# A change to a kernel

A Trainium2 kernel in raw Bass. Each change is traced through the code before it is run; then its result is given, and at the end why.

## The inputs

From the reference program:

~~~python
D_MODEL = 1024
BATCH = 1
SEQ = 256
DEPTH = 1
FOURIER_GROUPS = 4
FOURIER_GROUP_DIM = 128
D_FOURIER = FOURIER_GROUPS * FOURIER_GROUP_DIM
D_CONV = D_MODEL
CONV_WIDTH = 3
N_BRANCHES = 2
D_IN_PROJ = D_FOURIER + 3 * D_CONV + N_BRANCHES * D_MODEL
N_EXPERTS = 16
EC_CAPACITY = 2
D_EXPERT = 2048
N_MOD = 6
RMS_EPS = 1e-6
PLE_DIM = 256
HEAD_DIM = 64
DIFF_HEADS = 4
DIFF_QK = 2 * HEAD_DIM
DIFF_V = 2 * HEAD_DIM
DIFF_WIDTH = DIFF_HEADS * DIFF_V
DIL_HEADS = 8
DIL_WIDTH = DIL_HEADS * HEAD_DIM
DIL_PATTERNS = ((128, 1), (512, 4), (2048, 16))
MIX_WIDTH = DIFF_WIDTH + DIL_WIDTH
Q_BLOCK = 128
NORM_EPS = 1e-6
MASK_VALUE = -1e30
IN_SPLIT_SIZES = (
    DIFF_HEADS * DIFF_QK,
    DIFF_HEADS * DIFF_QK,
    DIFF_WIDTH,
    DIL_WIDTH,
    DIL_WIDTH,
    DIL_WIDTH,
    MIX_WIDTH,
)
IN_WIDTH = sum(IN_SPLIT_SIZES)
IN_SPLIT_IDX = tuple(int(v) for v in np.cumsum(IN_SPLIT_SIZES)[:-1])
_drawn_inputs = setup_inputs
def setup_inputs(seed=0):
    out = dict(first_inputs(seed))
    for name, value in second_inputs(seed + 1).items():
        if name != "x":
            out[name + "_2"] = value
    return out
def setup_inputs(seed=0):
    import zlib
    import numpy as np
    out = dict(_drawn_inputs(seed))
    spreads = {}
    factors = {'b_ada': 2.724,
     'g_norm_mix': 6.513,
     'b_gate': 8.0,
     'g_norm_moe': 8.0,
     'b_router': 8.0,
     'g_final': 2.761,
     'mix_norm_g_2': 4.783,
     'diff_q_norm_g_2': 8.0,
     'diff_k_norm_g_2': 8.0,
     'lambda_q1_2': 4.313,
     'lambda_k1_2': 3.138,
     'lambda_k2_2': 2.794,
     'diff_sub_norm_g_2': 8.0,
     'dil_q_norm_g_2': 8.0,
     'dil_k_norm_g_2': 8.0,
     'ple_norm_g_2': 8.0}
    for name, (base, spread) in spreads.items():
        noise = np.random.default_rng([zlib.crc32(name.encode()), seed]).standard_normal(out[name].shape)
        drawn = base * np.exp(spread * noise) if base else spread * noise
        out[name] = __import__('jax').numpy.asarray(drawn.astype(out[name].dtype))
    for name, factor in factors.items():
        out[name] = (out[name] * factor).astype(out[name].dtype)
    return out
~~~

## The kernel

This version passes the check below. Parts that the changes do not touch are left out, as marked.

~~~python
from contextlib import ExitStack
import numpy as np
import concourse.bass as bass
from concourse import mybir
F32 = mybir.dt.float32
F32R = mybir.dt.float32r
ALU = mybir.AluOpType
ACT = mybir.ActivationFunctionType
AX = mybir.AxisListType
P = 128
SEQ, D = 256, 1024
TT = SEQ // P
KD = D // P
BANK = 512
DF = 512
FG = DF // P
NE, CAP, DE = 16, 32, 2048
SLOT = 2048
RING = 16
EPS = 1e-6
UNPICKED = 1000.0
LAM_INIT = 0.2
DH = 64
SCALE = DH ** -0.5
ADA0, WIN, ADA1, ADA2, WF, WCO, WO = 8, 22, 8, 8, 2, 4, 4
HALF = BANK // 2
# ... lines 27 to 32 stand in the diff
C_C, C_GMIX, C_GMOE, C_MIX2, C_PLE, C_BADA, C_BGATE, C_CONV = 0, 8, 16, 24, 32, 40, 88, 104
Q_SHIFT_M, Q_SCALE_M, Q_GATE_M, Q_SHIFT_F, Q_SCALE_F, Q_GATE_F = 0, 8, 16, 24, 32, 40
def shape_constants():
    s = np.arange(SEQ)
    a = 2 * np.pi * np.outer(s, s) / SEQ
    dft_seq = np.concatenate([np.cos(a), np.sin(a)], 1) / np.sqrt(SEQ)
# ... lines 39 to 41 left out
    before = (g[:, None] < g[None, :]).astype(np.float32)
    slots = np.broadcast_to(np.arange(CAP) - UNPICKED, (P, CAP))
    small = np.concatenate([np.eye(P), before, slots], 1)
# ... lines 45 to 54 left out
HEAD_UNITS = [("fourier_in", 2), ("v0", 2), ("seq01", 0), ("c0", 2), ("seq23", 0), ("v1", 2),
# ... lines 56 to 73 left out
MIX_BANK = ((0, 2), (1, 3), (4, 5), (6, 7))
TURN_BANK = ((0, 0), (1, 1), (2, 2), (3, 0))
X_MIXED = 2 * WO
def build(nc, t, out):
    ctx = ExitStack()
    with ctx:
        def sem(name):
            return ctx.enter_context(nc.semaphore(name))
        BASE = 16512
        ring = nc.alloc_sbuf_tensor_at("ring", [P, RING, SLOT], F32, offset=BASE)
        ring_r = [nc.alloc_sbuf_tensor_at(f"ring_r{p}", [P, SLOT], F32R, offset=BASE + p * SLOT * 4) for p in range(RING)]
        psum = ctx.enter_context(nc.psum_tensor("psum", [P, 8, BANK], F32))
# ... lines 86 to 92 left out
        def shaped(ap, **dims):
            names = list(dims)
            return ap.rearrange(f"p ({' '.join(names)}) -> p {' '.join(names)}", **dims)
        x = shaped(own(TT * D), t=TT, d=D)
        xr_at = top[0]
        xr_flat = own(TT * D)
        xr = shaped(xr_flat, t=TT, d=D)
# ... lines 100 to 103 left out
        ident, before, slot_no = small[:, 0:P], small[:, P:2 * P], small[:, 2 * P:2 * P + CAP]
# ... lines 105 to 115 left out
        lam_in = shaped(own(4 * DH), v=4, d=DH)
# ... lines 117 to 123 left out
        gm_row, gf_row = cat_flat[:, 0:D], cat_flat[:, D:2 * D]
        cat = shaped(cat_flat, t=TT, d=D)
        gfin = own(D)
        stage = top[0]
        def area(at, n):
            assert stage + at + n <= SIZE, stage + at + n - SIZE
            return arena[:, stage + at:stage + at + n]
        def arena_at(at):
            return BASE + (RING * SLOT + at) * 4
        def parts(name, at, k):
            a = nc.alloc_sbuf_tensor_at(name, [P, k * SEQ], F32R, offset=arena_at(at))
            return shaped(a[:], k=k, s=SEQ)
        ht_hi, ht_lo = parts("ht_hi", ht_at, KD), parts("ht_lo", stage + 7688, KD)
        c_rep = shaped(area(0, 256), k=KD, r=32)
        dftg = area(256, 256)
        vt = shaped(area(512, 1024), k=4, s=SEQ)
        cv = shaped(area(1536, 4 * 258), k=4, s=258)
        conv = shaped(area(2568, 1024), k=4, s=SEQ)
        st_hi, st_lo = parts("st_hi", stage + 3592, KD), parts("st_lo", xr_at, KD)
        norm_tmp = shaped(area(3592, 2048), k=KD, s=SEQ)
        ga = shaped(area(5640, 2048), k=KD, s=SEQ)
        gb = [vt, conv]
        vec1, vec2, sig_c = area(3592, P), area(9736, P), area(3848, KD)
        mod_rows = [area(5640, BANK), area(1536, BANK), area(2048, BANK)]
        dfts = shaped(gfin, t=TT, n=2 * SEQ)
# ... lines 149 to 157 stand in the diff
        gw_cur = [shaped(area(8200 + 256 * h, 256), t=TT, r=4, s=CAP) for h in range(2)]
        gwt = shaped(area(8712, 256), t=TT, m=P)
        act_t = shaped(area(8968, BANK), c=4, m=P)
        pick_cur = [shaped(area(9480 + 64 * h, 64), t=TT, s=CAP) for h in range(2)]
        wr = shaped(area(9736, P), k=KD, e=NE)
        wr_scaled = shaped(area(9864, P), k=KD, e=NE)
        br, base = area(9992, NE), area(10008, NE)
# ... lines 165 to 168 left out
        quarter_sum = shaped(head_flat[:, 16:24], i=WO, t=TT)
        zero = nc.alloc_sbuf_tensor_at("zero", [P, BANK], mybir.dt.bfloat16, offset=arena_at(cat_at))[:]
        left_t = gm_row[:, 256:512]
        p_rows = shaped(gm_row[:, 512:1024], t=TT, c=SEQ)
        pick = shaped(ht_flat[:, 0:1024], t=TT, e=NE, s=CAP)
# ... lines 174 to 184 left out
        scores = [shaped(f, h=8, s=SEQ) for f in (xr_flat, s0_flat)]
# ... lines 186 to 188 left out
        pp = shaped(area(4096, 2048), t=TT, d=D)
        sqt = shaped(area(6144, 1024), t=TT, c=512)
        sgz = shaped(gfin, k=4, s=SEQ)
        pt = shaped(cat_flat[:, 0:2 * SEQ], c=2, s=SEQ)
        scale_row = cat_flat[:, 2 * SEQ:3 * SEQ]
        gt = shaped(s0_flat, t=TT, d=D)
        def bank(b, **dims):
            return shaped(psum[:, b, :], **dims) if dims else psum[:, b, :]
        x_loaded, tables_loaded, vec_loaded, lam_loaded = (sem(n) for n in ("x_loaded", "tables_loaded", "vec_loaded", "lam_loaded"))
        c_loaded, c_turned = sem("c_loaded"), sem("c_turned")
        first_hi, first_lo = sem("first_half_hi"), sem("first_half_lo")
        gain_loaded, gain_turned, gain_ready = sem("gain_loaded"), sem("gain_turned"), sem("gain_ready")
# ... lines 201 to 206 stand in the diff
        vec_turned, vec_ready = sem("vec_turned"), sem("vec_ready")
        sig_c_ready, c_ready = sem("sig_c_ready"), sem("c_ready")
        mod_rows_ready, mod_turned, mod_ready = sem("mod_rows_ready"), sem("mod_turned"), sem("mod_ready")
        gate_row_done, gate_row_ready = sem("gate_row_done"), sem("gate_row_ready")
        squared, mean_ready, root_ready, scale_ready, xr_ready = (sem(n) for n in ("squared", "mean_ready", "root_ready", "scale_ready", "xr_ready"))
        norm_turned = sem("norm_turned")
        norm_spread, norm_hi, norm_lo = sem("norm_spread"), sem("norm_hi"), sem("norm_lo")
        fm_hi_ready, st_hi_ready, st_ready, z_hi_ready, z_ready = (sem(n) for n in ("fm_hi_ready", "st_hi_ready", "st_ready", "z_hi_ready", "z_ready"))
        x_ready, zero_ready = sem("x_ready"), sem("zero_ready")
        shift_ready, base_done, base_ready = sem("shift_ready"), sem("base_done"), sem("base_ready")
        mix_done, x_turned, xt_act, xt_dve = (sem(n) for n in ("mix_done", "x_turned", "xt_act", "xt_dve"))
        slot_ready, taken = sem("slot_ready"), sem("taken")
# ... lines 219 to 226 left out
        scaled, cur_ready, gw_turned, gwt_ready = sem("scaled"), sem("cur_ready"), sem("gw_turned"), sem("gwt_ready")
        sig_ready, gated, act_ready, act_turned, act_t_ready = (sem(n) for n in ("sig_ready", "gated", "act_ready", "act_turned", "act_t_ready"))
        y_ready, scattered = sem("y_ready"), sem("scattered")
# ... lines 230 to 239 left out
        def columns(w, n, first=0):
# ... lines 241 to 259 left out
        assert len(head_stream) == HEAD_SLOTS
        tail_stream = []
        for name, _ in TAIL_UNITS:
            if name == "pp0":
                first_slot["w_pp"] = first_slot["pp1"] = FIRST_TAIL + len(tail_stream)
                tail_stream.append(rows_of(t["w_ple_proj_2"][0], (0, D), 0, 2))
# ... lines 266 to 269 left out
        tail_stream += [rows_of(t["w_out_2"][0], (0, D), 2 * i, 2) for i in range(4)]
        first_slot["w_gate"] = FIRST_TAIL + len(tail_stream)
        tail_stream += columns(t["w_ple_gate_2"][0], 4)
        def place(s):
            if s < HEAD_SLOTS:
# ... lines 275 to 281 stand in the diff
        def head_position(s):
            return (s - HEAD_SLOTS) % HEAD_RING
        def head_loads(p):
            return len([s for s in range(HEAD_SLOTS) if head_position(s) == p])
        def slot_in(s, **dims):
            return shaped(ring[:, place(s)[0], :], **dims)
        def arrived(eng, s):
            p, n = place(s)
            eng.wait_ge(loaded[p], 16 * n)
        head_split = [s for name, n in HEAD_UNITS if n for s in range(first_slot[name], first_slot[name] + n)]
        head_split += range(first_slot["w_o"], HEAD_SLOTS)
        tail_split = [s for s in range(FIRST_TAIL, FIRST_TAIL + len(tail_stream)) if s != first_slot["w_pp"]]
        split_no = {s: n for n, s in enumerate(head_split + tail_split)}
        part_place = {s: HEAD_RING + n % HEAD_PARTS for n, s in enumerate(head_split)}
# ... lines 296 to 322 left out
        def await_bank(eng, tag, u, j):
            s, n = ready_at[tag, u, j]
            eng.wait_ge(s, n)
# ... lines 326 to 333 left out
        head_u = {name: u for u, (name, _) in enumerate(HEAD_UNITS)}
# ... lines 335 to 343 left out
        def _(sp):
            for s, src in enumerate(head_stream):
                if s == X_AFTER:
                    sp.dma_start(x, t["x"][0].rearrange("(t p) d -> p t d", p=P)).then_inc(x_loaded, 16)
                if s == first_slot["v0"]:
                    sp.dma_start(dfts, t["dft_seq"].rearrange("(t p) n -> p t n", p=P)).then_inc(dft_loaded, 16)
                    sp.dma_start(dftg, t["dft_group"]).then_inc(dft_loaded, 16)
# ... lines 351 to 369 stand in the diff
                sp.dma_start(slot_in(s, k=src.shape[1], n=src.shape[2]), src).then_inc(loaded[place(s)[0]], 16)
            for c in range(4):
                sp.wait_ge(out_ready, TT * (c + 1))
                cols = slice(c * HALF, (c + 1) * HALF)
                sp.dma_start(out[0, :, cols].rearrange("(t p) d -> p t d", p=P), x[:, :, cols]).then_inc(stored, 16)
            sp.wait_ge(stored, 16 * 4)
        @block.gpsimd
        def _(pool):
# ... lines 378 to 383 left out
            pool.dma_start(vec2[4:5, :], t["diff_sub_norm_g_2"]).then_inc(gain_loaded, 16)
            pool.dma_start(vec2[5:5 + KD, :], t["g_final"].rearrange("(k p) -> k p", p=P)).then_inc(gain_loaded, 16)
            for n, name in enumerate(("lambda_q1_2", "lambda_k1_2", "lambda_q2_2", "lambda_k2_2")):
                pool.dma_start(lam_in[:, n, :], t[name][0].partition_broadcast(P)).then_inc(lam_loaded, 16)
            pool.wait_ge(gain_turned, 1)
# ... lines 389 to 396 stand in the diff
            pool.wait_ge(x_ready, X_MIXED)
            nc.gpsimd.memset(zero, 0.0).then_inc(zero_ready, 1)
            pool.dma_start(p_rows, t["p_2"][0, 0].rearrange("(t p) c -> p t c", p=P)).then_inc(side_loaded, 16)
            def take_pick(e, h):
                nc.gpsimd.tensor_copy(pick_cur[h], pick_flat[:, :, bass.ds(e * CAP, CAP)]).then_inc(taken, 1)
            def take_weigh(e, h):
                for tt in range(TT):
                    src = weigh_flat[:, tt, bass.ds(e * CAP, CAP)].unsqueeze(1).broadcast_to([P, 4, CAP])
                    nc.gpsimd.tensor_copy(gw_cur[h][:, tt], src).then_inc(taken, 1)
            pool.wait_ge(pick_ready, 6)
# ... lines 407 to 412 stand in the diff
                    take_pick(2 * i + (2 + h), h)
                    take_weigh(2 * i + (2 + h), h)
            pool.wait_ge(gw_turned, NE - 1)
            take_pick(NE - 1, 0)
            take_weigh(NE - 1, 0)
            for s in pool_split:
                pool.wait_ge(hi_ready, split_no[s] + 1)
                nc.gpsimd.tensor_tensor(ring_r[place(s)[0]][:], ring[:, place(s)[0], :], ring_r[part_place[s]][:].bitcast(F32),
                                        ALU.subtract).then_inc(lo_pool_ready, 1)
                if s == pool_split[0]:
                    pool.wait_ge(lo_pool_ready, 1)
                    pool.wait_ge(slot_used, FIRST_TAIL)
# ... lines 425 to 428 left out
                    pool.wait_ge(slot_used, first_slot["q_diff"] + 1)
                    pool.dma_start(bias, t["bias"].rearrange("(t p) h s -> p t h s", p=P)).then_inc(bias_loaded, 16)
        @block.tensor
        def _(pe):
            mm = nc.tensor.matmul
            def end_first(ins):
                ins.then_inc(first_ready, 1)
            def end_second(ins, slots):
                if slots:
                    ins.then_inc(slot_used, slots)
# ... lines 439 to 452 left out
            def transposed_product(s, u, act_parts):
                for j in range(2):
# ... lines 455 to 459 left out
                    last.then_inc(slot_used, 1)
            def columns_rows(s, to, act_parts, await_k=None, before_last=None):
# ... lines 462 to 470 left out
                last.then_inc(slot_used, 1)
# ... lines 472 to 479 left out
            def turn_norm(n, banks):
                if n == 0:
                    pe.wait_ge(xr_ready, 2)
                for q in range(4):
                    if n >= 3 and q % 2 == 0:
                        pe.wait_ge(x_ready, X_MIXED + (2 if n == 3 else 8) + q)
                    for c in range(2):
                        for tt in range(TT):
                            to = bank(banks[q], c=2, t=TT, m=P)[:, c, tt, :]
                            cols = slice((2 * q + c) * P, (2 * q + c + 1) * P)
# ... lines 490 to 567 left out
            for g, b, first in ((0, 1, 0), (1, 2, 2)):
                for n in range(2):
                    r = 32 * (first + n)
                    mm(bank(4 + 2 * g + n), ones[r:r + 1, :], mod_rows[b][r:r + 1, :], start=True, stop=True,
                       tile_position=(r, 0)).then_inc(gate_row_done, 1)
# ... lines 573 to 597 left out
            pe.wait_ge(z_ready, 2)
            mix_product(0, 0, early)
            mix_product(1, 0, early)
            pe.wait_ge(z_ready, 4)
# ... lines 602 to 609 left out
            mm(psum[:, 7, 0:NE], ones, shift_sum, start=True, stop=True).then_inc(base_done, 1)
            mix_product(2, 0, range(KD))
            mix_product(2, 1, range(KD))
            pe.wait_ge(x_ready, 4)
# ... lines 614 to 616 left out
            pe.wait_ge(x_ready, 6)
# ... lines 618 to 624 left out
            pe.wait_ge(x_ready, 7)
# ... lines 626 to 629 left out
            pe.wait_ge(x_ready, 8)
# ... lines 631 to 640 left out
            for b in range(4):
                mm(bank(4 + b), zero[:, 0:P], zero, start=True, stop=True)
            pe.wait_ge(mask_ready, 1)
            for tt in range(TT):
                last = nc.tensor.transpose(psum[:, 0, tt * NE:(tt + 1) * NE], left_t[0:NE, tt * P:(tt + 1) * P], ident[0:NE, 0:NE])
            last.then_inc(mask_turned, 1)
            pe.wait_ge(sel_ready, 1)
            mm(psum[:, 3, 0:NE], before, sel[:, 0, :], start=True, stop=True)
            mm(psum[:, 3, NE:2 * NE], ones, sel[:, 0, :], start=True, stop=False)
            mm(psum[:, 3, NE:2 * NE], before, sel[:, 1, :], start=False, stop=True).then_inc(slots_done, 1)
            def gather(h):
                for k in range(KD):
                    for tt in range(TT):
                        last = mm(bank(2)[:, k * CAP:(k + 1) * CAP], x[:, tt, k * P:(k + 1) * P], pick_cur[h][:, tt, :],
                                  start=(tt == 0), stop=(tt == 1))
# ... lines 656 to 705 stand in the diff
                    last = nc.tensor.transpose(bank(3, c=2, t=TT, m=P)[:, c, tt, :], p_rows[:, tt, c * P:(c + 1) * P], ident)
            last.then_inc(pt_turned, 1)
            turn_norm(3, SCATTER_BANKS)
            def score_product(a):
                kind = ("diff", "dil")[a // 2]
                await_read(pe, tfree, tail_u["turn_q_" + kind])
# ... lines 712 to 715 left out
                for j in range(4):
                    for c in range(2):
                        last = mm(bank(4 + j, c=2, s=SEQ)[:, c, :], q[:, j, c, (a % 2) * P:(a % 2 + 1) * P], k[:, j, :], start=True, stop=True)
                    last.then_inc(scores_done, 1)
            def out_product(first):
                for i in (first, first + 1):
# ... lines 722 to 729 left out
                    last.then_inc(slot_used, 1)
# ... lines 731 to 825 left out
        def _(act):
            f = nc.scalar.activation
            count = [0]
            def link(ins):
                count[0] += 1
                ins.then_inc(act_chain, 1)
                act.wait_ge(act_chain, count[0])
# ... lines 833 to 845 left out
            def half_squares(n, tt):
                cols = slice(n * BANK, (n + 1) * BANK)
# ... lines 848 to 851 left out
            def split_ahead(slots):
                for s in slots:
# ... lines 854 to 856 left out
                    f(ring_r[part_place[s]][:], ring[:, place(s)[0], :], ACT.Copy).then_inc(hi_ready, 1)
# ... lines 858 to 865 left out
            f(sig_c, psum[:, 7, 0:KD], ACT.Sigmoid).then_inc(sig_c_ready, 1)
            squares(0, lambda tt: act.wait_ge(x_loaded, 16))
            roots(0)
            def modulation_rows(b, from_bank):
                act.wait_ge(slot_used, first_slot[f"ada{b}_{KD - 1}"] + 1)
# ... lines 871 to 873 left out
            first, half = ring[:, place(s)[0], :], SLOT // 2
            arrived(act, s)
            f(ring_r[part_place[s]][:, 0:half], first[:, 0:half], ACT.Copy).then_inc(first_hi, 1)
            act.wait_ge(mod_ready, 1)
            for q in range(4):
                act.wait_ge(norm_spread, q + 1)
                f(ht_hi[:, 2 * q:2 * q + 2, :], norm_tmp[:, 2 * q:2 * q + 2, :], ACT.Copy).then_inc(norm_hi, 1)
                if q == 0:
                    f(ring_r[part_place[s]][:, half:], first[:, half:], ACT.Copy).then_inc(hi_ready, 1)
            split_ahead([first_slot["fourier_in"] + 1])
            for u, (name, _) in enumerate(HEAD_UNITS):
# ... lines 885 to 889 left out
                if name == "fourier_in":
                    await_bank(act, "head", u, 0)
                    f(u_rows[:, 0, :], bank(b), ACT.Copy).then_inc(free[b], 1)
                elif name in ("v0", "v1"):
                    await_bank(act, "head", u, 0)
                    f(vt[:, 0:2, :], bank(b, c=2, s=SEQ), ACT.Copy).then_inc(free[b], 1)
                elif name in ("seq01", "seq23"):
                    await_bank(act, "head", u, 0)
                    f(ab[:, 2 * (name == "seq23"), :], bank(b), ACT.Copy).then_inc(free[b], 1)
                elif name == "group":
                    for j in range(2):
                        await_bank(act, "head", u, j)
# ... lines 902 to 912 left out
                elif name[:2] in ("ga", "gb"):
                    if name == "gb0":
                        await_read(act, free, head_u["c1"])
                    elif name == "gb1":
                        act.wait_ge(st_ready, 4)
                    for j in range(2):
                        await_bank(act, "head", u, j)
# ... lines 920 to 923 left out
                            ins = f(gate, bank(b + j, c=2, s=SEQ)[:, c, :], ACT.Sigmoid, bias=col[:, at:at + 1])
                        ins.then_inc(free[b + j], 1)
            split_ahead([first_slot["w_o"] + 2, first_slot["w_o"] + 3])
            load_root()
            def quarter_squares(i):
# ... lines 929 to 935 stand in the diff
                f(xt[:, 2 * c:2 * c + 2, :], bank(TURN_BANK[i][0], c=2, s=SEQ), ACT.Copy).then_inc(xt_act, 1)
            quarter_squares(0)
            quarter_squares(1)
            keep_turned(0)
            keep_turned(1)
# ... lines 941 to 949 left out
            with act.Fori(0, NE // 2) as i:
                for h in range(2):
                    act.wait_ge(slot_used, 2 * EXPERT_SLOTS * i + (HEAD_SLOTS + h * EXPERT_SLOTS + 8))
                    f(sig_a, bank(0), ACT.Sigmoid).then_inc(sig_ready, 1)
                    act.wait_ge(gw_turned, 2 * i + (h + 1))
                    f(gwt, bank(3, t=4, m=P)[:, 0:TT, :], ACT.Copy).then_inc(gwt_ready, 1)
                    act.wait_ge(act_turned, 2 * i + (h + 1))
                    f(act_t, bank(0, c=4, m=P), ACT.Copy).then_inc(act_t_ready, 1)
# ... lines 958 to 962 left out
            squares(2, lambda tt: act.wait_ge(x_ready, X_MIXED + 4))
            squares(3, lambda tt: act.wait_ge(x_ready, X_MIXED + 4 + tt + 1), xg, shaped(wt_flat, t=TT, d=D))
# ... lines 965 to 972 left out
            for u, (name, _) in enumerate(TAIL_UNITS):
                b = 2 * (u % 2)
                split_ahead(tail_ahead.get(u, ()))
                if name in ("q_diff", "k_diff", "q_dil", "k_dil"):
                    i = ("q_diff", "k_diff", "q_dil", "k_dil").index(name)
                    act.wait_ge(row_scale_ready, 1)
                    for tt in range(TT):
                        await_bank(act, "tail", u, tt)
# ... lines 981 to 983 left out
                        f(sqt[:, tt, :], bank(b + tt), ACT.Square, scale=r).then_inc(qk_squared, 1)
# ... lines 985 to 987 left out
                elif name.startswith("turn_q"):
                    i = int(name == "turn_q_dil")
                    act.wait_ge(memset_done, 7)
                    await_bank(act, "tail", u, 0)
# ... lines 992 to 995 left out
                elif name.startswith("turn_k"):
                    i = int(name == "turn_k_dil")
                    await_bank(act, "tail", u, 0)
                    f(kt[i][:, 0:2, :], bank(b, c=2, s=SEQ), ACT.Copy, scale=gain[:, 2 * i + 1:2 * i + 2]).then_inc(tfree[b], 1)
                elif name in ("v_diff", "v_dil"):
                    at = 512 * (name == "v_dil")
                    await_bank(act, "tail", u, 0)
                    f(v[:, 0, at:at + 512], bank(b), ACT.Copy, scale=stat[:, 3, 3, 0:1]).then_inc(tfree[b], 1)
                elif name == "scale_row":
                    await_bank(act, "tail", u, 0)
# ... lines 1006 to 1052 left out
        def _(dve):
            count = [0]
            V = nc.vector
            def link(ins):
                count[0] += 1
                ins.then_inc(dve_chain, 1)
                dve.wait_ge(dve_chain, count[0])
# ... lines 1060 to 1082 left out
            def split_norm(banks, scale, at):
                for q in range(4):
                    dve.wait_ge(norm_hi, at + q + 1)
                    for c in range(2):
                        k = 2 * q + c
                        ins = V.scalar_tensor_tensor(ht_lo[:, k, :], bank(banks[q], c=2, s=SEQ)[:, c, :], scale[:, k:k + 1],
                                                     ht_hi[:, k, :].bitcast(F32), ALU.mult, ALU.subtract)
                    ins.then_inc(norm_lo, 1)
            def modulation_columns(b, from_bank):
                dve.wait_ge(mod_turned, b + 1)
                src = bank(from_bank, c=4, g=4, r=32)[:, :, :, 0].rearrange("p c g -> p g c")
# ... lines 1094 to 1124 left out
            first, first_r, half = ring[:, place(s)[0], :], ring_r[part_place[s]], SLOT // 2
# ... lines 1126 to 1138 left out
            for u, (name, _) in enumerate(HEAD_UNITS):
# ... lines 1140 to 1149 left out
                    V.tensor_copy(ab[:, 2 * (name == "seq23") + 1, :], bank(b + 1)).then_inc(free[b + 1], 1)
# ... lines 1151 to 1154 left out
                elif name in ("c0", "c1"):
                    await_read(dve, free, head_u["v" + name[1]])
                    dve.wait_ge(memset_done, 3)
                    for j in range(2):
                        await_bank(dve, "head", u, j)
# ... lines 1160 to 1162 left out
                    for tap in range(3):
                        for c in range(4):
                            w = C_CONV + tap * KD + 4 * int(name[1]) + c
                            src = cv[:, c, tap:tap + SEQ]
                            if tap == 0:
                                ins = V.tensor_scalar(conv[:, c, :], src, col[:, w:w + 1], None, ALU.mult)
                            else:
                                ins = V.scalar_tensor_tensor(conv[:, c, :], src, col[:, w:w + 1], conv[:, c, :], ALU.mult, ALU.add)
                        link(ins)
                elif name in ("b0", "b1"):
                    for j in range(2):
                        await_bank(dve, "head", u, j)
# ... lines 1175 to 1180 left out
                elif name in ("ya0", "ya1"):
                    await_read(dve, free, head_u["ga" + name[2]])
                    for j in range(2):
                        await_bank(dve, "head", u, j)
                        k = 4 * int(name[2]) + 2 * j
                        V.tensor_tensor(ga[:, k:k + 2, :], bank(b + j, c=2, s=SEQ), ga[:, k:k + 2, :], ALU.mult).then_inc(free[b + j], 1)
                elif name in ("yb0", "yb1"):
                    await_read(dve, free, head_u["gb" + name[2]])
                    await_read(dve, free, head_u["ya" + name[2]])
                    for j in range(2):
                        await_bank(dve, "head", u, j)
# ... lines 1192 to 1194 left out
                        V.tensor_tensor(ga[:, k:k + 2, :], ga[:, k:k + 2, :], gate, ALU.add).then_inc(free[b + j], 1)
# ... lines 1196 to 1199 left out
                    if name == "yb0":
                        modulation_columns(1, 6)
                        modulation_columns(2, 7)
                        V.scalar_tensor_tensor(mod_a[:, KD:2 * KD], mod_t[:, Q_SCALE_F:Q_SCALE_F + KD], 1.0, col[:, C_GMOE:C_GMOE + KD],
                                               ALU.add, ALU.mult).then_inc(mod_ready, 1)
            split_ahead([first_slot["w_o"] + 2, first_slot["w_o"] + 3])
            dve.wait_ge(lam_loaded, 64)
            for n in range(2):
                link(V.tensor_tensor(lam_in[:, 2 * n, :], lam_in[:, 2 * n, :], lam_in[:, 2 * n + 1, :], ALU.mult))
                V.tensor_reduce(lam_s[:, n:n + 1], lam_in[:, 2 * n, :], AX.X, ALU.add).then_inc(lam_sums, 1)
            dve.wait_ge(gate_bias_loaded, 32)
            for g, row in ((0, gm_row), (1, gf_row)):
                for n in range(2):
                    dve.wait_ge(gate_row_done, 2 * g + n + 1)
                    cols = slice(n * BANK, (n + 1) * BANK)
                    V.tensor_tensor(row[:, cols], bank(4 + 2 * g + n), row[:, cols], ALU.add).then_inc(gate_row_ready, 1)
# ... lines 1216 to 1220 left out
            link(V.tensor_tensor(wr_shift, wr, spread(mod_t[:, Q_SHIFT_F:Q_SHIFT_F + KD]), ALU.mult))
            V.tensor_reduce(shift_sum, wr_shift.rearrange("p k e -> p e k"), AX.X, ALU.add).then_inc(shift_ready, 1)
            def mix_quarter(i, tt):
                c = WO_COLUMNS[i]
                cols = slice(c * HALF, (c + 1) * HALF)
                if tt:
# ... lines 1227 to 1235 stand in the diff
            for i in range(2):
                for tt in range(TT):
                    mix_quarter(i, tt)
            dve.wait_ge(base_done, 1)
            V.tensor_tensor(base, psum[:, 7, 0:NE], br, ALU.add).then_inc(base_ready, 1)
# ... lines 1241 to 1249 left out
            for tt in range(TT):
                ins = V.scalar_tensor_tensor(logit[:, tt, :], psum[:, 4 + tt, 0:NE], stat[:, 1, 3, tt:tt + 1], base, ALU.mult, ALU.add)
# ... lines 1252 to 1272 left out
            def gathered_rows(h, n):
                dve.wait_ge(gathered, n)
                spread = lambda at: at.unsqueeze(2).broadcast_to([P, KD, CAP])
                V.tensor_tensor(cur[h], bank(2)[:, 0:KD * CAP].rearrange("p (k s) -> p k s", k=KD), spread(mod_a[:, KD:2 * KD]), ALU.mult).then_inc(scaled, 1)
                dve.wait_ge(scaled, n)
                V.tensor_tensor(cur[h], cur[h], spread(mod_t[:, Q_SHIFT_F:Q_SHIFT_F + KD]), ALU.add).then_inc(cur_ready, 1)
            gathered_rows(0, 1)
            for tt in range(TT):
                V.tensor_tensor(pick[:, tt], slot_of[:, tt, :].unsqueeze(2).broadcast_to([P, NE, CAP]),
                                slot_no.unsqueeze(1).broadcast_to([P, NE, CAP]), ALU.is_equal).then_inc(pick_ready, 1)
            dve.wait_ge(prob_ready, 1)
            dve.wait_ge(pick_ready, 2)
            for tt in range(TT):
                V.tensor_tensor(weigh[:, tt], pick[:, tt], prob[:, tt, :].unsqueeze(2).broadcast_to([P, NE, CAP]), ALU.mult).then_inc(pick_ready, 1)
# ... lines 1287 to 1290 left out
            with dve.Fori(0, NE // 2) as i:
                for h in range(2):
# ... lines 1293 to 1296 left out
                    dve.wait_ge(slot_used, 2 * EXPERT_SLOTS * i + (HEAD_SLOTS + h * EXPERT_SLOTS + 16))
                    V.tensor_tensor(act_h, bank(1), sig_a, ALU.mult).then_inc(act_ready, 1)
                    dve.wait_ge(slot_used, 2 * EXPERT_SLOTS * i + (HEAD_SLOTS + (h + 1) * EXPERT_SLOTS))
                    for n in range(2):
                        V.tensor_tensor(y[:, n, :], bank(2 + n), gf_row[:, n * BANK:(n + 1) * BANK], ALU.mult).then_inc(y_ready, 1)
            split_ahead([first_slot["q_diff"]])
            dve.wait_ge(scattered, NE)
            for n in range(2):
                for tt in range(TT):
                    cols = slice(n * BANK, (n + 1) * BANK)
# ... lines 1307 to 1313 left out
            first = stat[:, 2, 3, :]
# ... lines 1315 to 1351 left out
            def diff_weights(a):
# ... lines 1353 to 1359 left out
                for hh in range(4):
                    ins = V.scalar_tensor_tensor(s[:, 2 * hh, :], s[:, 2 * hh + 1, :], soft[:, a, 3, 2 * hh + 1:2 * hh + 2], s[:, 2 * hh, :],
                                                 ALU.mult, ALU.add)
                ins.then_inc(w_ready, 1)
            for u, (name, _) in enumerate(TAIL_UNITS):
# ... lines 1365 to 1421 left out
                elif name.startswith("turn_cat"):
                    i = int(name[-1])
                    dve.wait_ge(z_gated, 2 * i + 2)
                    for j in range(2):
                        await_bank(dve, "tail", u, j)
                        k = 4 * i + 2 * j
                        if i == 0:
                            ins = V.scalar_tensor_tensor(szt[:, k:k + 2, :], bank(b + j, c=2, s=SEQ), sub_gain, szt[:, k:k + 2, :], ALU.mult, ALU.mult)
                        else:
                            ins = V.tensor_tensor(szt[:, k:k + 2, :], bank(b + j, c=2, s=SEQ), szt[:, k:k + 2, :], ALU.mult)
# ... lines 1432 to 1443 left out
            for n in range(2):
                for tt in range(TT):
                    cols = slice(n * BANK, (n + 1) * BANK)
# ... lines 1447 to 1451 left out
            for c in range(4):
                cols = slice(c * HALF, (c + 1) * HALF)
# ... lines 1454 to 1482 left out
~~~

## The check

Each version is built for the chip and then run in the instruction-level simulator with its race detector on. The run must end, and the outputs must be finite and agree with the reference within bounds. A version can fail by a data race, a semaphore race, a deadlock, NaN or inf, wrong values, a read of memory that it has not written, or a refusal by the build. The simulator fills memory that was never written with NaN and refuses most reads of bytes that still belong to an earlier tile.

## Change 1, to the kernel above

~~~diff
--- before.py
+++ after.py
@@ -27,6 +27,7 @@
 HEAD_SLOTS = ADA0 + WIN + ADA1 + ADA2 + WF + WCO + WO
 EXPERT_SLOTS = 24
 HEAD_PARTS, HEAD_RING = 4, RING - 4
+EXTRA = 4
 TAIL_ROOM, TAIL_PARTS = 8, 3
 TAIL_RING = RING - TAIL_ROOM - TAIL_PARTS
 FIRST_TAIL = HEAD_SLOTS + NE * EXPERT_SLOTS
@@ -149,9 +150,11 @@
         u_rows = shaped(gm_row, t=TT, d=DF)
         ab = shaped(xr_flat, g=FG, s=2 * SEQ)
         fm_lo, fm_hi = parts("fm_lo", cat_at, FG), parts("fm_hi", cat_at + D, FG)
-        mix_tmp = shaped(area(1536, 4 * HALF), j=4, c=HALF)
+        mix_tmp = area(7424, HALF)
         diag_r = shaped(area(7168, 2 * P), t=TT, m=P)
-        xt = shaped(area(3592, KD * SEQ), k=KD, s=SEQ)
+        extra = nc.alloc_sbuf_tensor_at("extra", [P, EXTRA, SLOT], F32, offset=arena_at(stage - D))
+        squares_out = area(7168, HALF)
+        xt = shaped(xr_flat, k=KD, s=SEQ)
         sig_a, act_h = xr_flat[:, 0:BANK], xr_flat[:, BANK:2 * BANK]
         y = shaped(xr_flat[:, 2 * BANK:4 * BANK], n=2, c=BANK)
         cur = [shaped(area(7688 + 256 * h, 256), k=KD, s=CAP) for h in range(2)]
@@ -201,6 +204,7 @@
         dft_loaded, side_loaded, bias_loaded = (sem(n) for n in ("dft_loaded", "side_loaded", "bias_loaded"))
         router_loaded, gate_bias_loaded = sem("router_loaded"), sem("gate_bias_loaded")
         loaded = [sem(f"slot{p}_loaded") for p in range(RING)]
+        extra_loaded = [sem(f"extra{e}_loaded") for e in range(EXTRA)]
         slot_used = sem("slot_used")
         memset_done = sem("memset_done")
         hi_ready, lo_ready, lo_pool_ready = sem("hi_ready"), sem("lo_ready"), sem("lo_pool_ready")
@@ -275,7 +279,7 @@
                 return head_position(s), s // HEAD_RING + 1
             e = s - HEAD_SLOTS
             if s < FIRST_TAIL:
-                return e % RING, head_loads(e % RING) + e // RING + 1
+                return e % RING, head_loads(e % RING) + e // RING + (1 if e % RING >= EXTRA else 0)
             n = s - FIRST_TAIL
             p = RING - TAIL_RING + n % TAIL_RING
             return p, head_loads(p) + NE * EXPERT_SLOTS // RING + n // TAIL_RING + 1
@@ -351,19 +355,34 @@
                 if s >= HEAD_RING:
                     sp.wait_ge(slot_used, s - HEAD_RING + 1)
                 sp.dma_start(slot_in(s, k=src.shape[1], n=src.shape[2]), src).then_inc(loaded[place(s)[0]], 16)
-            with sp.Fori(0, NE // 2) as i:
-                for h in range(2):
-                    for j in range(EXPERT_SLOTS):
-                        s = HEAD_SLOTS + h * EXPERT_SLOTS + j
-                        w = t[("w_gate_e", "w_up_e", "w_down_e")[j // 8]][0]
-                        w = w[bass.ds(2 * i + h, 1)]
-                        if j < 16:
-                            src = w[:, (j % 8) * P:(j % 8 + 1) * P, :].rearrange("e (k p) n -> p (e k) n", p=P)
-                        else:
-                            src = w[:, (j - 16) * 2 * P:(j - 15) * 2 * P, :].rearrange("e (k p) n -> p (e k) n", p=P)
-                        before = HEAD_RING if s < HEAD_SLOTS + HEAD_RING else RING
-                        sp.wait_ge(slot_used, 2 * EXPERT_SLOTS * i + (s - before + 1))
-                        sp.dma_start(slot_in(s, k=src.shape[1], n=src.shape[2]), src).then_inc(loaded[place(s)[0]], 16)
+            def expert_source(i, e):
+                h, j = divmod(e, EXPERT_SLOTS)
+                w = t[("w_gate_e", "w_up_e", "w_down_e")[j // 8]][0]
+                w = w[bass.ds(2 * i + h, 1)]
+                if j < 16:
+                    return w[:, (j % 8) * P:(j % 8 + 1) * P, :].rearrange("e (k p) n -> p (e k) n", p=P)
+                return w[:, (j - 16) * 2 * P:(j - 15) * 2 * P, :].rearrange("e (k p) n -> p (e k) n", p=P)
+            def load_expert(i, e):
+                src = expert_source(i, e)
+                s = HEAD_SLOTS + e
+                sp.dma_start(slot_in(s, k=src.shape[1], n=src.shape[2]), src).then_inc(loaded[place(s)[0]], 16)
+            for e in [*range(RING, RING + EXTRA), *range(EXTRA, 8)]:
+                sp.wait_ge(slot_used, HEAD_SLOTS - HEAD_RING + e % RING + 1)
+                load_expert(0, e)
+            sp.wait_ge(z_ready, 4)
+            for e in range(EXTRA):
+                src = expert_source(0, e)
+                sp.dma_start(shaped(extra[:, e, :], k=src.shape[1], n=src.shape[2]), src).then_inc(extra_loaded[e], 16)
+            for e in range(8, RING):
+                sp.wait_ge(slot_used, HEAD_SLOTS - (HEAD_RING if e < HEAD_RING else RING) + e + 1)
+                load_expert(0, e)
+            for e in range(RING + EXTRA, 2 * EXPERT_SLOTS):
+                sp.wait_ge(slot_used, HEAD_SLOTS + e - RING + 1)
+                load_expert(0, e)
+            with sp.Fori(1, NE // 2) as i:
+                for e in range(2 * EXPERT_SLOTS):
+                    sp.wait_ge(slot_used, 2 * EXPERT_SLOTS * i + (HEAD_SLOTS + e - RING + 1))
+                    load_expert(i, e)
             for n, src in enumerate(tail_stream):
                 s = FIRST_TAIL + n
                 sp.wait_ge(slot_used, FIRST_TAIL - TAIL_RING + n + 1 if n < TAIL_RING else s - TAIL_RING + 1)
@@ -389,8 +408,6 @@
             with nc.allow_non_contiguous_dma(reason="64 B rows of the small router"):
                 pool.dma_start(wr, t["w_router"][0].rearrange("(k p) e -> p k e", p=P)).then_inc(router_loaded, 16)
             pool.dma_start(br, t["b_router"][0].partition_broadcast(P)).then_inc(router_loaded, 16)
-            await_bank(pool, "head", head_u["seq23"], 1)
-            pool.dma_start(gfin, t["g_final"].partition_broadcast(P)).then_inc(side_loaded, 16)
             await_bank(pool, "head", head_u["ya1"], 1)
             for row, q in ((gm_row, Q_GATE_M), (gf_row, Q_GATE_F)):
                 pool.dma_start(row, t["b_ada"][0, q * P:q * P + D].partition_broadcast(P)).then_inc(gate_bias_loaded, 16)
@@ -407,6 +424,8 @@
             take_weigh(0, 0)
             take_pick(1, 1)
             take_weigh(1, 1)
+            pool.wait_ge(slot_used, HEAD_SLOTS + EXTRA)
+            pool.dma_start(gfin, t["g_final"].partition_broadcast(P)).then_inc(side_loaded, 16)
             with pool.Fori(0, NE // 2 - 1) as i:
                 for h in range(2):
                     pool.wait_ge(gw_turned, 2 * i + (h + 1))
@@ -656,50 +675,56 @@
                 last.then_inc(gathered, 1)
             pe.wait_ge(slot_ready, 2)
             gather(0)
-            with pe.Fori(0, NE // 2) as i:
+            def expert(i, h, first=False):
+                def weights(j, **dims):
+                    e = h * EXPERT_SLOTS + j
+                    if first and e < EXTRA:
+                        pe.wait_ge(extra_loaded[e], 16)
+                        return shaped(extra[:, e, :], **dims)
+                    p, n = place(HEAD_SLOTS + e)
+                    pe.wait_ge(loaded[p], 48 * i + 16 * n)
+                    return shaped(ring[:, p, :], **dims)
+                def hidden_product(b):
+                    for k in range(KD):
+                        w = weights(8 * b + k, g=4, n=512)
+                        for g in range(4):
+                            last = mm(psum[32 * g:32 * g + 32, b, :], cur[h][:, k, :], w[:, g, :],
+                                      start=(k == 0), stop=(k == KD - 1), tile_position=(0, 32 * g))
+                        last.then_inc(slot_used, 1)
+                pe.wait_ge(cur_ready, 2 * i + (h + 1))
+                hidden_product(0)
+                pe.wait_ge(taken, 6 * i + 3 * h + 5)
+                gather(1 - h)
+                for tt in range(TT):
+                    last = nc.tensor.transpose(bank(3, t=4, m=P)[:, tt, :], gw_cur[h][:, tt].rearrange("p r s -> p (r s)"), ident)
+                last.then_inc(gw_turned, 1)
+                hidden_product(1)
+                pe.wait_ge(act_ready, 2 * i + (h + 1))
+                for c in range(4):
+                    last = nc.tensor.transpose(bank(0, c=4, m=P)[:, c, :], act_h[:, c * P:(c + 1) * P], ident)
+                last.then_inc(act_turned, 1)
+                pe.wait_ge(act_t_ready, 2 * i + (h + 1))
+                pe.wait_ge(gwt_ready, 2 * i + (h + 1))
+                pe.wait_ge(cur_ready, 2 * i + (h + 2))
+                for j in range(8):
+                    w = weights(16 + j, k=2, n=D)
+                    for n in range(2):
+                        for kk in range(2):
+                            f = 2 * j + kk
+                            q = f % 4
+                            last = mm(psum[32 * q:32 * q + 32, 2 + n, :], act_t[:, f % 4, (f // 4) * CAP:(f // 4 + 1) * CAP],
+                                      w[:, kk, n * BANK:(n + 1) * BANK], start=(f < 4), stop=(f >= 12), tile_position=(0, 32 * q))
+                    last.then_inc(slot_used, 1)
+                pe.wait_ge(y_ready, 4 * i + 2 * (h + 1))
+                for tt in range(TT):
+                    for n in range(2):
+                        last = mm(bank(4 + 2 * tt + n), gwt[:, tt, :], y[:, n, :], start=False, stop=True, skip_group_check=True)
+                last.then_inc(scattered, 1)
+            for h in range(2):
+                expert(0, h, first=True)
+            with pe.Fori(1, NE // 2) as i:
                 for h in range(2):
-                    def slot_wait(j):
-                        s = HEAD_SLOTS + h * EXPERT_SLOTS + j
-                        p, n = place(s)
-                        pe.wait_ge(loaded[p], 48 * i + 16 * n)
-                        return s
-                    def hidden_product(b):
-                        for k in range(KD):
-                            s = slot_wait(8 * b + k)
-                            for g in range(4):
-                                last = mm(psum[32 * g:32 * g + 32, b, :], cur[h][:, k, :], slot_in(s, g=4, n=512)[:, g, :],
-                                          start=(k == 0), stop=(k == KD - 1), tile_position=(0, 32 * g))
-                            last.then_inc(slot_used, 1)
-                    pe.wait_ge(cur_ready, 2 * i + (h + 1))
-                    hidden_product(0)
-                    pe.wait_ge(taken, 6 * i + 3 * h + 5)
-                    gather(1 - h)
-                    for tt in range(TT):
-                        last = nc.tensor.transpose(bank(3, t=4, m=P)[:, tt, :], gw_cur[h][:, tt].rearrange("p r s -> p (r s)"), ident)
-                    last.then_inc(gw_turned, 1)
-                    hidden_product(1)
-                    pe.wait_ge(act_ready, 2 * i + (h + 1))
-                    for c in range(4):
-                        last = nc.tensor.transpose(bank(0, c=4, m=P)[:, c, :], act_h[:, c * P:(c + 1) * P], ident)
-                    last.then_inc(act_turned, 1)
-                    pe.wait_ge(act_t_ready, 2 * i + (h + 1))
-                    pe.wait_ge(gwt_ready, 2 * i + (h + 1))
-                    pe.wait_ge(cur_ready, 2 * i + (h + 2))
-                    for j in range(8):
-                        s = slot_wait(16 + j)
-                        w = slot_in(s, k=2, n=D)
-                        for n in range(2):
-                            for kk in range(2):
-                                f = 2 * j + kk
-                                q = f % 4
-                                last = mm(psum[32 * q:32 * q + 32, 2 + n, :], act_t[:, f % 4, (f // 4) * CAP:(f // 4 + 1) * CAP],
-                                          w[:, kk, n * BANK:(n + 1) * BANK], start=(f < 4), stop=(f >= 12), tile_position=(0, 32 * q))
-                        last.then_inc(slot_used, 1)
-                    pe.wait_ge(y_ready, 4 * i + 2 * (h + 1))
-                    for tt in range(TT):
-                        for n in range(2):
-                            last = mm(bank(4 + 2 * tt + n), gwt[:, tt, :], y[:, n, :], start=False, stop=True, skip_group_check=True)
-                    last.then_inc(scattered, 1)
+                    expert(i, h)
             pe.wait_ge(side_loaded, 32)
             for c in range(2):
                 for tt in range(TT):
@@ -929,7 +954,7 @@
                 for tt in range(TT):
                     cols = slice(WO_COLUMNS[i] * HALF, (WO_COLUMNS[i] + 1) * HALF)
                     act.wait_ge(x_ready, 2 * i + tt + 1)
-                    f(xr[:, tt, cols], x[:, tt, cols], ACT.Square, accum_out=quarter_sum[:, i, tt:tt + 1]).then_inc(squared, 1)
+                    f(squares_out, x[:, tt, cols], ACT.Square, accum_out=quarter_sum[:, i, tt:tt + 1]).then_inc(squared, 1)
             def keep_turned(i):
                 c = WO_COLUMNS[i]
                 act.wait_ge(x_turned, i + 1)
@@ -1227,9 +1252,8 @@
                     dve.wait_ge(slot_used, first_slot["w_o"] + i + 1)
                 else:
                     dve.wait_ge(mix_done, i + 1)
-                tmp = mix_tmp[:, 2 * (i % 2) + tt, :]
-                link(V.tensor_tensor(tmp, bank(MIX_BANK[i][tt])[:, 0:HALF], gm_row[:, cols], ALU.mult))
-                V.tensor_tensor(x[:, tt, cols], x[:, tt, cols], tmp, ALU.add).then_inc(x_ready, 1)
+                link(V.tensor_tensor(mix_tmp, bank(MIX_BANK[i][tt])[:, 0:HALF], gm_row[:, cols], ALU.mult))
+                V.tensor_tensor(x[:, tt, cols], x[:, tt, cols], mix_tmp, ALU.add).then_inc(x_ready, 1)
             def keep_last(tt):
                 dve.wait_ge(x_turned, 4 + tt)
                 V.tensor_copy(xt[:, 6:8, tt * P:(tt + 1) * P], bank(TURN_BANK[3][tt], c=2, s=SEQ)[:, :, tt * P:(tt + 1) * P]).then_inc(xt_dve, 1)
~~~

### Trace

1. Hunks in order.
   - `EXTRA = 4`.
   - `mix_tmp` moves to `area(7424, 256)`. `squares_out` is new at `area(7168, 256)`. `extra` is new at `stage - D`. `xt` moves onto `xr_flat`.
   - Four semaphores `extra_loaded`.
   - `place` counts one load fewer for expert positions 0 to 3.
   - SP loads the first expert pair outside the loop, in another order, with the first four slots in `extra`; the loop starts at 1.
   - Pool loads `gfin` later.
   - PE peels the first pair into `expert(0, h, first=True)`.
   - ACT squares into `squares_out`; DVE uses the single `mix_tmp`.

2. Ring constants. HEAD_SLOTS = 8+22+8+8+2+4+4 = 56 and HEAD_RING = 12. `head_position(s)` is (s-56) % 12, so position 0 holds s = 8, 20, 32, 44 (4 loads) and position 4 holds 0, 12, 24, 36, 48 (5 loads).
   - e = 16 goes to position 0 with count 4+1+0 = 5: the first expert load there.
   - e = 4 goes to position 4 with count 5+0+1 = 6, and e = 20 with 7.
   - In iteration 1, e = 0 has `place` count 4. PE waits 48+64 = 112, which is load 7: four head loads, e = 16, e = 32 and this one.
   - The last iteration adds 48 each time, for three loads per position.

   The load counts agree.

3. Do the SP waits protect each ring slot?
   - e = 16 waits for 56-12+0+1 = 45, so s = 44 is used.
   - e = 7 waits for 52, so s = 51.
   - e = 8 waits for 53, so s = 52. e = 12 waits for 56-16+13 = 53 and e = 15 for 56, as before the change.
   - e = 20 waits for 61, after e = 4. e = 32 waits for 73, after e = 16.
   - Iteration 1, e = 0 waits for 48+56-16+1 = 89, after e = 32.

   Each wait names the previous occupant. The tail ring is positions 11 to 15, outside the altered positions.

4. Can SP hang at `sp.wait_ge(z_ready, 4)`? All 56 head loads are issued before it, and PE needs no expert slot to reach `mix_product`. e = 8 onward come after, and are needed only by `hidden_product(1)`. Pool waits for `slot_used` 60, which the fourth product of expert 0 gives, and the picks for experts 0 and 1 are issued before that wait. No cycle appears.

5. Bytes under `extra`. `gfin` is the last allocation before `stage`, so `extra` starts at `gfin` and spans 4*2048 = 8192 floats, stage-1024 to stage+7168. Slots:
   - extra[0]: -1024 to 1024
   - extra[1]: 1024 to 3072
   - extra[2]: 3072 to 5120
   - extra[3]: 5120 to 7168

   Below lie, among others, `dfts`, `c_rep`, `dftg`, `vt`, `cv`, `conv`, `norm_tmp`, `vec1`, `sig_c`, `st_hi`, most of `ga`, and `mod_rows`. `squares_out` and `mix_tmp` lie above 7168 and do not meet it.

6. Old readers, one by one. SP passes `slot_used` 52 and `z_ready` 4 before the first `extra` DMA.
   - `st_hi` is read by PE for the w_co products, which precede w_o; count 52 covers s = 51.
   - `vt` and `conv`, as gates, are read by DVE in `yb0` and `yb1`; `ga` feeds z. `z_ready` 4 closes the DVE reads, if its increments sit in the left-out lines of the `yb` branch.
   - `gfin` is now loaded after `slot_used` 60, that is, after e = 3 is consumed; `side_loaded` still reaches 32 for PE.

7. `mod_rows` remains. `mod_rows = [area(5640, BANK), area(1536, BANK), area(2048, BANK)]`, so rows 1 and 2 occupy 1536 to 2560, wholly inside extra[1]. Their last printed reader is on PE:
   `mm(bank(4 + 2 * g + n), ones[r:r + 1, :], mod_rows[b][r:r + 1, :], ...).then_inc(gate_row_done, 1)`, with b = 1, r = 0, 32 and b = 2, r = 64, 96. Is it finished when SP issues the DMA?

8. Where does that read stand? It cannot precede unit c1: `mod_rows[1]` shares bytes with `cv`, which c0 and c1 use. The gate loop is at the top level of the PE function, so the loop over the head units, which contains c1 and also yb1, must come before it if it is one loop. It precedes `pe.wait_ge(z_ready, 2)` and the first `mix_product`, so it precedes the w_o increments 53 to 56. PE's order is therefore: yb1 (up to 52), four gate products, mixing. The PE head loop itself is left out.

9. What does `z_ready` 4 prove? DVE must read the banks of yb1, form z, split it and increment. PE waits for 2 before `early`, and for 4 before the second half, so two increments belong to each of yb0 and yb1. In DVE order the `yb` units come before `dve.wait_ge(gate_row_done, 2 * g + n + 1)`. So the chain to `z_ready` 4 starts at yb1's product on PE, which is before the gate products, and never returns through `gate_row_done`. Count 52 also comes before them.

10. Could another wait on SP supply the edge? Before the `extra` DMAs SP waits for 45 to 52 and for `z_ready`; none of these is incremented by a gate product or after one. The waits for 53 and above follow the `extra` DMAs in SP's order. The old `mix_tmp` also covered 1536 to 2560, but DVE wrote it after waiting for all four `gate_row_done`; that edge does not extend to SP. The DMA ports are separate from PE's, and the Trainium skill's architecture page says engines run independently unless a semaphore joins them. In time the short gate products may well finish first, but no printed line orders them.

11. `xt` on `xr_flat`: its writers wait for `x_turned`, issued by PE after its `st_lo` reads. The later `sig_a` waits for `slot_used` 64, after the router products on PE. Ordered.

12. `mix_tmp` is now single. The product is linked before the add; the next product rewrites it behind the add on the same engine. That is a write after a read in one queue, which the PSUM page calls strict FIFO for VectorE. `squares_out` is rewritten by successive ACT squares and never read. `ga`'s tail under both is retired before `x_ready` 1, if the z reads are as in step 6. `diag_r` shares 7168; its uses are left out.

13. New operands: `extra` is F32 in SBUF with the shapes of the ring, legal for PE. `weights` waits for `extra_loaded[e]` 16, with one DMA on each semaphore. In `expert(0, 1)`, e starts at 24, so only h = 0 reads `extra`.

14. Weighing: the counts and the ring agree, and no hang appears. The one unclosed access is the DMA into extra[1] against the gate products' read of `mod_rows[1]` and `mod_rows[2]`. The forecast is a data race there, with doubt from the left-out PE head loop and z lines.

Verdict before the run: it fails with a data race (chance of passing: 30 in 100).

### Result

The version failed with a data race.

~~~text
RaceCondition: Single-core race (core 0)
WRITE(extra_73) without proper synchronization with prior op READ(arena_66) which is PE instruction #1488, but this WRITE is only synchronized with PE instructions through #1487. The current op is SDMA packets on HWDGE queue of SP (qSPDynamicHW) engines 0,1,2,3,4,5,6,7,8,9,10,11,12,13,14,15 (#68 on engine 0).
Prior Instruction I-2345 :  PE Matmult wait:S[mod_ready]>=2 out=[dt.float32@psum_set+2048:[[4096, 128], [1, 512]]] in=[dt.float32@arena_66_set+11912:[[20400, 1], [1, 512]], dt.float32@arena_66_set+6432:[[20400, 1], [1, 128]]] start_tensor_calc=True stop_tensor_calc=True tile_size=(32, 128) tile_position=(0, 0)  update:S[gate_row_done]++1
Current Instruction I-199 :  SP DMACopy out=[dt.float32@extra_73_set+2048:[[8192, 128], [1, 2048]]] in=[dt.float32@in_w_gate_e_set+262144:[[2048, 128], [1, 2048]]] queue=qSPDynamicHW mode=Copy oob_is_err=True cce_op=AluOpType.bypass single_packet=False ant_dge_precooked=True  update:S[extra1_loaded]+=16
~~~

## Trying a fix

Steps 7 to 10 found this fault. The arena read at +11912, with row 0 and `psum` +2048 (bank 4), is the gate product b = 1, n = 0; the write at `extra` +2048 is `extra[1]`. SP is ordered through PE #1487, and the gate product is #1488. SP needs all four `gate_row_done` increments.

~~~diff
--- before.py
+++ after.py
@@ -371,4 +371,5 @@
                 load_expert(0, e)
             sp.wait_ge(z_ready, 4)
+            sp.wait_ge(gate_row_done, 4)
             for e in range(EXTRA):
                 src = expert_source(0, e)
~~~

The four gate products are the only printed increments of `gate_row_done`, so count 4 orders SP behind every read of `mod_rows[1]` and `mod_rows[2]`, and behind all earlier PE work. They need no expert slot and all head loads are already issued, so no cycle should arise. The `z_ready` wait stays for the readers of `ga`. What remains is a second fault in left-out lines: another user of the bytes under `extra`, or `diag_r` beside `squares_out`. Chance of passing: 80 in 100.

The patched version failed with a data race.

~~~text
RaceCondition: Single-core race (core 0)
WRITE(arena_66) without proper synchronization with prior op READ(arena_66) which is DVE instruction #132, but this WRITE is only synchronized with DVE instructions through #131.
Prior Instruction I-5497 : DVE TensorTensor wait:S[dve_chain]>=18 out=[dt.float32@arena_66_set:[[20400, 128], [1, 256]]] in=[dt.float32@arena_66_set:[[20400, 128], [1, 256]], dt.float32@arena_66_set+17800:[[20400, 128], [1, 256]]] op=AluOpType.add  update:S[x_ready]++1
Current Instruction I-5499 : DVE TensorTensor wait:S[slot_used]>=53 out=[dt.float32@arena_66_set+17800:[[20400, 128], [1, 256]]] in=[dt.float32@psum_set+1024:[[4096, 128], [1, 256]], dt.float32@arena_66_set+7304:[[20400, 128], [1, 256]]] op=AluOpType.mult  update:S[dve_chain]++1
Prior Instruction Traceback:
  File 
~~~

### A second try, on top of the first

The `extra` race is gone; another fault that it hid now shows. In the failing version `stage` is 10376, so +17800 is `mix_tmp` at 7424. The earlier DVE add reads it (#132); the next product, waiting only for `slot_used` 53, rewrites it, ordered through #131, the linked product. Step 12 let queue order stand for completion. The change merged four buffers into one. The product needs the previous add's `x_ready` count, 2 * i + tt. The same slip stands on ACT: successive squares all write `squares_out`, where they wrote separate columns of `xr`, and `x_ready` comes from DVE, which does not await them. Their `squared` base count rests on left-out lines, so `link` orders the squares and an in-place copy of each sum keeps one `squared` increment.

~~~diff
--- before.py
+++ after.py
@@ -956,5 +956,6 @@
                     cols = slice(WO_COLUMNS[i] * HALF, (WO_COLUMNS[i] + 1) * HALF)
                     act.wait_ge(x_ready, 2 * i + tt + 1)
-                    f(squares_out, x[:, tt, cols], ACT.Square, accum_out=quarter_sum[:, i, tt:tt + 1]).then_inc(squared, 1)
+                    link(f(squares_out, x[:, tt, cols], ACT.Square, accum_out=quarter_sum[:, i, tt:tt + 1]))
+                    f(quarter_sum[:, i, tt:tt + 1], quarter_sum[:, i, tt:tt + 1], ACT.Copy).then_inc(squared, 1)
             def keep_turned(i):
                 c = WO_COLUMNS[i]
@@ -1254,4 +1255,5 @@
                 else:
                     dve.wait_ge(mix_done, i + 1)
+                dve.wait_ge(x_ready, 2 * i + tt)
                 link(V.tensor_tensor(mix_tmp, bank(MIX_BANK[i][tt])[:, 0:HALF], gm_row[:, cols], ALU.mult))
                 V.tensor_tensor(x[:, tt, cols], x[:, tt, cols], mix_tmp, ALU.add).then_inc(x_ready, 1)
~~~

Each product now follows the add that read `mix_tmp`, and each square follows the one before it. The counts on `x_ready` match the waits in `quarter_squares`, and DVE waits only for its own earlier adds, so no cycle arises. The copy runs after the linked sum, and `squared` keeps its total. The `act_chain` counter grows in program order. The doubt is a left-out user of `act_chain`, of `diag_r` at 7168, or another old reader of moved bytes. Chance of passing: 73 in 100.

The patched version passed the check.

The second run bears out the `mix_tmp` fault, and the pass of the third confirms the twice patched version in the simulator; it was not run on a chip. The first try looked for a second fault only in left-out lines, but the reuse of `mix_tmp` stands in printed ones. The patch cures both faults shown. The `squares_out` hunk was never run alone, so its need is unproven. It gives up overlap between successive squares and adds eight small copies. All of `extra` waits for the gate products, though only `extra[1]` holds their rows. The wait could stand just before the load of `extra[1]`, which would free `extra[0]` from it; that order was not run.

## Why change 1 failed

The rule is the message's own: a write needs proper synchronization with the prior read. Before the change, DVE wrote these bytes through the old `mix_tmp` after its `gate_row_done` waits, and no expert load went there. A chip is exposed too: the architecture page calls unsynchronized concurrent access a real hazard, though whether the load would overtake the product was not run.

The second fault has the same rule within one engine, here DVE: the check asks for a completion wait or an explicit drain before a buffer is rewritten behind its reader, and place in the DVE queue counts as neither. No run shows whether a chip would meet this second fault. Before the change the old `mix_tmp` gave each of four successive quarter pieces its own buffer, so the next product did not meet the add before it.

The trace in hindsight. The forecast was right, and by the real cause. Steps 7 to 10 decided it: `mod_rows[1]` inside extra[1], and neither `slot_used` 52 nor `z_ready` 4 lying behind the gate products. Step 4 is loose: e = 16 to 19 are loaded before `z_ready`, and slots from e = 16 serve the down products of expert 0 and all of expert 1, not `hidden_product(1)` of expert 0; its finding of no hang does not depend on this. Steps 8 and 9 rested on the left-out PE head loop and the left-out `z_ready` increments; the first message bears out what they were used for, since SP's synchronization with PE ends just before the gate product. It does not show how many `z_ready` increments belong to each `yb` unit. Step 6 also leaned on left-out `yb` lines. Step 12 was wrong to pass the single `mix_tmp` on queue order: the second run refused just that rewrite. Step 14 was therefore wrong to call the load into extra[1] the one unclosed access. It passed `squares_out` too; the patched version orders those squares, but whether the checker would object without that was not run.

To carry over. When a load is moved early into a buffer laid over old scratch areas, list every reader and writer of each overlapped area on every engine, and check that the loading queue's waits are met only after the last of them has completed, not merely after a later-looking stage of another engine. When several scratch buffers are merged into one, see that each rewrite stands behind a wait or an explicit drain that is met only after the last read and the last write have completed, even on the same engine. A wait already there serves if it implies that.
